# A change to a kernel

A Trainium2 kernel in Tile for eight cores. Each change is traced through the code before it is run; then its result is given, and at the end why.

## The inputs

From the reference program:

~~~python
D_MODEL = 1024
BATCH = 1
SEQ = 1024
DEPTH = 2
ROPE_THETA = 10000.0
QBLOCK = 128
NORM_EPS = 1e-6
NEG_INF = -1e30
MLA_HEADS = 8
MLA_Q_LORA = 384
MLA_KV_LORA = 256
MLA_NOPE = 64
MLA_ROPE = 32
MLA_V = 64
SWA_HEADS = 8
SWA_KV_HEADS = 2
SWA_HD = 64
SWA_WINDOW = 128
DIFF_HEADS = 4
DIFF_HD = 64
FOX_HEADS = 8
FOX_HD = 64
FORGET_BIAS_MEAN = 3.0
EVEN_WIDTH = MLA_HEADS * MLA_V + SWA_HEADS * SWA_HD
ODD_WIDTH = DIFF_HEADS * 2 * DIFF_HD + FOX_HEADS * FOX_HD
EVEN_SPLITS = [MLA_Q_LORA, MLA_KV_LORA, MLA_ROPE, SWA_HEADS * SWA_HD,
               SWA_KV_HEADS * SWA_HD, SWA_KV_HEADS * SWA_HD, EVEN_WIDTH]
ODD_SPLITS = [DIFF_HEADS * 2 * DIFF_HD, DIFF_HEADS * 2 * DIFF_HD, DIFF_HEADS * 2 * DIFF_HD,
              FOX_HEADS * FOX_HD, FOX_HEADS * FOX_HD, FOX_HEADS * FOX_HD, FOX_HEADS, ODD_WIDTH]
EVEN_IN = sum(EVEN_SPLITS)
ODD_IN = sum(ODD_SPLITS)
kernel_name = 'hybrid_mla_swa_diff_fox_block'
_drawn_inputs = setup_float32
def setup_float32(seed: int = 0) -> dict:
    key = jax.random.key(0)
    ks = jax.random.split(key, 20)
    n_even = (DEPTH + 1) // 2
    n_odd = DEPTH // 2
    def nrm(k, shape, std):
        return std * jax.random.normal(k, shape, jnp.float32)
    return {
        'x': nrm(ks[0], (BATCH, SEQ, D_MODEL), 1.0),
        'c': nrm(ks[1], (BATCH, D_MODEL), 1.0),
        'w_ada': nrm(ks[2], (DEPTH, D_MODEL, 3 * D_MODEL), 0.5 * D_MODEL ** -0.5),
        'b_ada': nrm(ks[3], (DEPTH, 3 * D_MODEL), 0.01),
        'g_pre': 1.0 + nrm(ks[4], (DEPTH, D_MODEL), 0.02),
        'g_post': 1.0 + nrm(ks[5], (DEPTH, D_MODEL), 0.02),
        'ev_w_in': nrm(ks[6], (n_even, D_MODEL, EVEN_IN), D_MODEL ** -0.5),
        'ev_q_norm': 1.0 + nrm(ks[7], (n_even, MLA_Q_LORA), 0.02),
        'ev_kv_norm': 1.0 + nrm(ks[8], (n_even, MLA_KV_LORA), 0.02),
        'ev_w_uq': nrm(ks[9], (n_even, MLA_Q_LORA, MLA_HEADS * (MLA_NOPE + MLA_ROPE)), MLA_Q_LORA ** -0.5),
        'ev_w_ukv': nrm(ks[10], (n_even, MLA_KV_LORA, MLA_HEADS * (MLA_NOPE + MLA_V)), MLA_KV_LORA ** -0.5),
        'ev_sinks': nrm(ks[11], (n_even, SWA_HEADS), 0.5),
        'ev_w_out': nrm(ks[12], (n_even, EVEN_WIDTH, D_MODEL), EVEN_WIDTH ** -0.5),
        'od_w_in': nrm(ks[13], (n_odd, D_MODEL, ODD_IN), D_MODEL ** -0.5),
        'od_forget_bias': FORGET_BIAS_MEAN + nrm(ks[14], (n_odd, FOX_HEADS), 0.5),
        'od_lambda': nrm(ks[15], (n_odd, 4, DIFF_HD), 0.1),
        'od_subln': 1.0 + nrm(ks[16], (n_odd, 2 * DIFF_HD), 0.02),
        'od_w_out': nrm(ks[17], (n_odd, ODD_WIDTH, D_MODEL), ODD_WIDTH ** -0.5),
    }
def setup_float32(seed=0):
    import zlib
    import numpy as np
    out = dict(_drawn_inputs(seed))
    spreads = {}
    factors = {'b_ada': 3.006,
     'g_pre': 5.278,
     'g_post': 6.526,
     'ev_q_norm': 8.0,
     'ev_kv_norm': 8.0,
     'ev_sinks': 8.0,
     'od_subln': 8.0}
    for name, (base, spread) in spreads.items():
        noise = np.random.default_rng([zlib.crc32(name.encode()), seed]).standard_normal(out[name].shape)
        drawn = base * np.exp(spread * noise) if base else spread * noise
        out[name] = __import__('jax').numpy.asarray(drawn.astype(out[name].dtype))
    for name, factor in factors.items():
        out[name] = (out[name] * factor).astype(out[name].dtype)
    return out
def setup_inputs():
    return {k: jnp.asarray(v).astype(jnp.bfloat16) for k, v in setup_float32(0).items()}
~~~

## The kernel

This version passes the check below. Parts that the changes do not touch are left out, as marked.

~~~python
import math
import numpy as np
import ml_dtypes
from concourse import mybir
import concourse.bass as bass
from concourse.replica_groups import get_cc_xor_peer_info
BF = mybir.dt.bfloat16
F16 = mybir.dt.float16
F32 = mybir.dt.float32
AX = mybir.AxisListType
ALU = mybir.AluOpType
ACTF = mybir.ActivationFunctionType
GROUPS = [list(range(8))]
SEQ = 1024
NEG = -1e30
EPS = 1e-6
LAM_INIT = 0.8 - 0.6 * math.exp(-0.3 * 1)
CAUSAL = [[7], [0, 1], [6], [2], [5], [3], [4]]
WINDOW = [[0, 1], [2, 3], [4, 5], [6, 7]]
def input_shard_spec():
    ax = ("core_a", "core_b", "hbm")
    return {
        "w_ada": (None, None, ax),
        "b_ada": (None, ax),
    }
def _rope(dim):
# ... lines 27 to 40 left out
    ident = np.eye(128, dtype=np.float16)
    upper = np.triu(np.ones((128, 128), np.float32))
    return trig, cb, ident, upper
def kernel(tc, ins, outs):
    nc = tc.nc
    V, A, G, T, S = nc.vector, nc.scalar, nc.gpsimd, nc.tensor, nc.sync
# ... lines 47 to 53 left out
    with tc.sbuf_pool(name="per", bufs=1) as per, tc.sbuf_pool(name="wk", bufs=2) as wk, \
# ... lines 55 to 58 left out
        def P(shape, dt, name, tag=None):
            return per.tile(shape, dt, name=name, tag=tag or name)
        def W(shape, dt, tag, bufs=None):
            return wk.tile(shape, dt, tag=tag, name=tag, **({} if bufs is None else {"bufs": bufs}))
        def pS(shape, dt=F32):
            return psS.tile(shape, dt, tag="s", name="s")
        def pT(shape, dt=F32):
            return psT.tile(shape, dt, tag="st", name="st")
        def pO(shape, dt=F32):
            return psO.tile(shape, dt, tag="op", name="op")
        def pF(shape, dt=F32):
            return psF.tile(shape, dt, tag="fl", name="fl")
        mod0 = P([128, 8, 3], F32, "mod0")
        mod1 = P([128, 8, 3], F32, "mod1")
        rM = P([128, 8, 322], F16, "rM")
        rS = P([128, 8, 322], F16, "rS")
        rD = P([128, 8, 386], F16, "rD")
        rF = P([128, 8, 324], F16, "rF")
        oM = P([128, 8, 64], F16, "oM")
        oS = P([128, 8, 64], F16, "oS")
        oD = P([128, 8, 128], F16, "oD")
        oF = P([128, 8, 64], F16, "oF")
        xall = P([128, 8, 1024], BF, "xall")
        cw = P([8, 128], BF, "cw")
        S.dma_start(out=cw[:], in_=ins["c"].rearrange("b (k p) -> (b k) p", p=128))
        id8 = P([8, 8], BF, "id8")
        S.dma_start(out=id8[:], in_=id8_d[:])
        wada0 = P([128, 8, 384], BF, "wada0", "wada")
        S.dma_start(out=wada0[:], in_=ins["w_ada"][0].rearrange("(k p) n -> p k n", p=128))
        bv = P([6, 128], BF, "bv")
        S.dma_start(out=bv[:], in_=ins["b_ada"].rearrange("l (k p) -> (l k) p", p=128))
        cb = P([128, 640], BF, "cb")
        S.dma_start(out=cb[:], in_=cb_d[:])
        identB = cb[:, 0:128]
        xo = P([128, 1024], BF, "xo")
        S.dma_start(out=xo[:], in_=ins["x"][0][bass.ds(pid * 128, 128), :])
        ident = P([128, 128], F16, "ident")
        S.dma_start(out=ident[:], in_=ident_d[:])
        gv = P([32, 128], BF, "gv")
        S.dma_start(out=gv[0:16, :], in_=ins["g_pre"].rearrange("l (k p) -> (l k) p", p=128))
        S.dma_start(out=gv[16:32, :], in_=ins["g_post"].rearrange("l (k p) -> (l k) p", p=128))
        trig = P([128, 384], F32, "trig")
        S.dma_start(out=trig[:], in_=trig_d[bass.ds(pid * 128, 128), :])
        latn = P([128, 640], BF, "latn")
        S.dma_start(out=latn[:, 0:384], in_=ins["ev_q_norm"][0:1, :].broadcast_to([128, 384]))
        S.dma_start(out=latn[:, 384:640], in_=ins["ev_kv_norm"][0:1, :].broadcast_to([128, 256]))
# ... lines 105 to 109 left out
        w0g = P([128, 8, 1024], BF, "w0g", "T3")
        wo0 = P([128, 8, 1024], BF, "wo0", "T4")
        wo0d = ins["ev_w_out"][0].rearrange("(k p) n -> p k n", p=128)
        w1d = ins["od_w_in"][0].rearrange("(k p) n -> p k n", p=128)
        w1qk = P([128, 8, 1024], BF, "w1qk")
        wff = P([128, 8, 8], BF, "wff")
        w1f = xall
        nsk = P([128, 1], F32, "nsk")
        sinkb = P([128, 1], BF, "sinkb")
        sinkf = P([128, 1], F32, "sinkf")
# ... lines 120 to 134 left out
        def rsqrt(ss, n, tag):
            width = ss[0].shape[1]
            r = W([128, width], F32, tag)
            t = W([128, width], F32, tag + "t")
            if len(ss) == 2:
                V.scalar_tensor_tensor(t[:], ss[0], n * EPS, ss[1], op0=ALU.add, op1=ALU.add)
            else:
                V.tensor_scalar(t[:], ss[0], n * EPS, None, op0=ALU.add)
            G.tensor_tensor(r[:], t[:], mhalf[:, 0:width], op=ALU.pow)
            return r
# ... lines 145 to 149 left out
        with cc_cm as cc:
            sems = list(cc.sems)
            def after(load, trigger):
                tc.add_manual_dep(load.ins, trigger.ins.name,
                                  mybir.DependencyInfo(mybir.DependencyClass.Sync, mybir.DependencyReason.DATA),
                                  reason="exchange before bulk load")
            def warm_pe(n, pool=None):
                ps = (pool or pF)([128, 512])
                for _ in range(n):
                    T.matmul(ps[:], wz[:, 0:128], wz[:], start=True, stop=True)
            def a2a(dst, src, parts=None):
                sem = sems.pop(0)
                inc = 0
                for p, a, b in parts or [(128, 0, dst.shape[2])]:
                    inc += cc.remote_dma_broadcast_einops(dst[0:p, :, a:b], src[0:p, :, a:b], remote_sem=sem,
                                                          rearrange="R p S f -> S p R f")
                cc.wait_inc(sem, inc, acquire=[dst[:]])
            def allgather(dst, src):
                sem = sems.pop(0)
                inc = cc.remote_dma_broadcast_einops(dst[:], src[:], remote_sem=sem, repeat="R p f -> S p R f")
                cc.wait_inc(sem, inc, acquire=[dst[:]])
            warm_pe(3)
            cps = pO([128, 8], BF)
# ... lines 173 to 184 left out
            def ada_mm(wa, ps):
                for c in range(3):
                    for k in range(8):
                        T.matmul(ps[:, c, :], wa[:, k, c * 128:(c + 1) * 128], cond[:, k, :],
                                 start=(k == 0), stop=(k == 7))
            def ada_send(l, dst, ps):
                m = P([128, 3], F32, f"modme{l}")
                tmp = W([128, 3], F32, "adat")
                V.tensor_tensor(tmp[:], ps[:, :, 0], bcol[:, 3 * l:3 + 3 * l], op=ALU.add)
                last = V.tensor_tensor(m[:], ps[:, :, 1], tmp[:], op=ALU.add)
                allgather(dst, m)
                return last
# ... lines 197 to 218 left out
            A.activation(jk[:, 0:512], xo[:, 0:512], ACTF.Square, accum_out=ssx[:, 0:1])
            V.scalar_tensor_tensor(jk[:, 512:1024], xo[:, 512:1024], 1.0, xo[:, 512:1024], op0=ALU.mult, op1=ALU.mult, accum_out=ssx[:, 1:2])
            r0 = rsqrt([ssx[:, 0:1], ssx[:, 1:2]], 1024, "r0")
            id32 = W([128, 128], F32, "gt")
            V.tensor_scalar(id32[:], ident[:], 32.0, None, op0=ALU.mult)
            gps = pO([128, 32], BF)
            T.transpose(gps[:], gv[:], identB[0:32, 0:32])
            V.tensor_copy(gcol[:], gps[:])
# ... lines 227 to 251 left out
            KO = [0, 4, 1, 5, 2, 6, 3, 7]
            gpr = {}
            def gate_cols(l, modf):
                gc = W([128, 8], F32, "gc")
                G.tensor_tensor(gc[:], modf[:, 16:24], gcol[:, 16 + 8 * l:24 + 8 * l], op=ALU.mult)
                gb = W([128, 8, 128], F16, "gb", bufs=1)
                G.tensor_scalar(gb[:], gc[:].unsqueeze(2).broadcast_to([128, 8, 128]), 32.0, None, op0=ALU.mult)
                gpr[l] = (gb, P([128, 1024], F16, f"gp{l}", "GP"), [])
            def gate_mm(l, b):
                ps = pF([128, 512])
                for k in range(4):
                    T.matmul(ps[:, k * 128:(k + 1) * 128], gpr[l][0][:, 4 * b + k, :], ident[:], start=True, stop=True)
                gpr[l][2].append(ps)
            def gate_ev(l, b):
                A.activation(gpr[l][1][:, b * 512:(b + 1) * 512], gpr[l][2][b][:], ACTF.Identity)
            def proj(ps, lhs, w, a, b, order=None):
                n = w.shape[1]
                order = order or list(range(n))
                for k in order:
                    T.matmul(ps, lhs[:, k, :], w[:, k, a:b], start=(k == order[0]), stop=(k == order[-1]))
# ... lines 272 to 334 left out
            def kT_mm(g):
                for h in range(4):
                    for k in range(2):
                        T.matmul(kTp[g][:, h, :], wkv4[:, k, 4 * g + h, 0:64], latT[:, 3 + k, :], start=(k == 0), stop=(k == 1))
# ... lines 339 to 375 left out
            def pairs_T(zr, H):
                tp = pT([128, H // 2, 128], F16)
                for b in range(H // 2):
                    T.transpose(tp[:, b, :], zr[:, 2 * b:2 * b + 2, :].rearrange("p h d -> p (h d)"), ident[:])
                return tp
            def swa_q():
                tp = pairs_T(zrq, 8)
                sS2 = sS[0:64].rearrange("p (b e) f -> p b e f", e=2)
                A.activation(sS2[:, :, 0, 0:128], tp[0:64], ACTF.Identity)
                A.activation(sS2[:, :, 1, 0:128], tp[64:128], ACTF.Identity)
                rot_k()
            def swa_k():
                tp = pairs_T(zrk, 2)
                for g in range(2):
                    s_ready = A.activation(sS[0:64, 4 * g:4 * g + 4, 128:256], tp[g * 64:(g + 1) * 64].broadcast_to([64, 4, 128]), ACTF.Identity)
                a2a(rS, sS, [(64, 0, 256), (128, 256, 322)])
                after(S.dma_start(out=wada1[:], in_=ins["w_ada"][1].rearrange("(k p) n -> p k n", p=128)), s_ready)
                S.dma_start(out=wo0[:, 0:4, :], in_=wo0d[:, 0:4, :])
                S.dma_start(out=wo0[:, 4:8, :], in_=wo0d[:, 4:8, :])
                gate_cols(0, modf0)
            class Item:
                def __init__(self, blocks, r, arow, naug, qaug, voff, dv, window, emit, after=None):
                    self.blocks, self.r, self.arow, self.naug = blocks, r, arow, naug
                    self.qaug, self.voff, self.dv, self.window, self.emit, self.after = qaug, voff, dv, window, emit, after
                    self.keys = [(i, j) for i in blocks for j in range(max(i - 1, 0) if window else 0, i + 1)]
                    self.i0, self.m = blocks[0], len(blocks)
                def s(self):
                    self.sp = [pS([128, 512]) for _ in range(0, len(self.keys), 4)]
                    red = W([128, 2], F32, "red", bufs=4)
                    todo = []
                    pos = 0
                    for i in self.blocks:
                        js = [j for i_, j in self.keys if i_ == i]
                        for b in range(0, len(js), 4):
                            e = min(b + 4, len(js))
                            t = self.sp[(pos + b) // 4]
                            o = (pos + b) % 4 * 128
                            last = e == len(js)
                            w = (e - b) * 128
                            T.matmul(t[:, o:o + w], self.r[:, i, 0:128], self.r[:, js[b]:js[b] + e - b, 128:256],
                                     start=True, stop=not last)
                            if last:
                                mw = 256 if self.window and len(js) == 2 else 128
                                T.matmul(t[:, o + w - mw:o + w], identB, cb[:, 384 - mw:384], start=False, stop=True)
                            todo.append((i, t, o, w))
                        pos += len(js)
                    direct = not self.window and len(self.keys) <= 4
                    if self.window and len(self.keys) == 4:
                        V.tensor_reduce(red[:], self.sp[0][:].rearrange("p (m k) -> p m k", m=2), axis=AX.X, op=ALU.max, negate=True)
                    else:
                        for n, (i, t, o, w) in enumerate(todo):
                            V.tensor_reduce(self.qaug[:, i, 0:1] if direct else red[:, n:n + 1], t[:, o:o + w],
                                            axis=AX.X, op=ALU.max, negate=True)
                    if self.window:
                        V.tensor_tensor(self.qaug[:, self.i0:self.i0 + self.m, 0], red[:, 0:self.m], nsk[:].broadcast_to([128, self.m]), op=ALU.min)
                    elif not direct:
                        V.tensor_tensor(self.qaug[:, self.i0, 0:1], red[:, 0:1], red[:, 1:2], op=ALU.min)
                def row(self):
                    a, b = self.arow, self.arow + self.naug
                    for n, i in enumerate(self.blocks):
                        T.matmul(self.sp[0][a:b, n * 128:(n + 1) * 128], self.qaug[:, i, :], ident[:], start=True, stop=True)
                    A.activation(self.r[a:b, self.i0:self.i0 + self.m, 0:128],
                                 self.sp[0][a:b, 0:self.m * 128].rearrange("p (m q) -> p m q", m=self.m), ACTF.Identity)
                    if self.window:
                        self.se = W([128, 2], F32, "se", bufs=4)
                        A.activation(self.se[:, 0:self.m], self.qaug[:, self.i0:self.i0 + self.m, 0], ACTF.Exp, bias=sinkf[:])
                def st(self):
                    self.pe = []
                    for b in range(0, len(self.keys), 4):
                        ks = self.keys[b:b + 4]
                        t = pT([128, 4, 128])
                        for n, (i, j) in enumerate(ks):
                            mask = 512 if j == i else 384 if self.window else None
                            T.matmul(t[:, n, :], self.r[:, j, 128:256], self.r[:, i, 0:128], start=True, stop=mask is None)
                            if mask is not None:
                                T.matmul(t[:, n, :], identB, cb[:, mask:mask + 128], start=False, stop=True)
                        p = W([128, 4, 128], BF, "pe", bufs=6)
                        A.activation(p[:, 0:len(ks), :], t[:, 0:len(ks), :], ACTF.Exp)
                        self.pe.append(p)
                def pv(self):
                    m, dv = self.m, self.dv
                    op = pO([128, m, dv + 1])
                    for n, i in enumerate(self.blocks):
                        mine = [(c, j) for c, (i_, j) in enumerate(self.keys) if i_ == i]
                        for c, j in mine:
                            T.matmul(op[:, n, :], self.pe[c // 4][:, c % 4, :], self.r[:, j, self.voff:self.voff + dv + 1],
                                     start=(c == mine[0][0]), stop=(c == mine[-1][0]))
                    den = op[:, :, dv]
                    if self.window:
                        d = W([128, 2], F32, "den")
                        V.tensor_tensor(d[:, 0:m], den, self.se[:, 0:m], op=ALU.add)
                        den = d[:, 0:m]
                    rec = W([128, 2], F32, "rec", bufs=4)
                    V.reciprocal(rec[:, 0:m], den)
                    V.tensor_tensor(self.emit[:, self.i0:self.i0 + m, :], op[:, :, 0:dv],
                                    rec[:, 0:m].unsqueeze(2).broadcast_to([128, m, dv]), op=ALU.mult)
                    if self.after:
                        self.after()
            def pipeline(items, fillers):
                n = len(items)
                for t in range(-2, n + 1):
                    if t + 2 < n:
                        items[t + 2].s()
                    if 0 <= t + 1 < n:
                        items[t + 1].row()
                    if 0 <= t < n:
                        items[t].st()
                    if 0 <= t - 1 < n:
                        items[t - 1].pv()
                    if fillers:
                        for f in fillers.pop(0):
                            f()
                for fs in fillers:
                    for f in fs:
                        f()
            def gate_part(sg, lhs, w, c, n=256):
                box = {}
                def mm():
                    box["z"] = zg = pF([128, n])
                    proj(zg[:], lhs, w, c, c + n)
                def th():
                    box["t"] = t = W([128, n], F32, "gt")
                    A.activation(t[:], box["z"][:], ACTF.Tanh, scale=0.5)
                def ev():
                    V.scalar_tensor_tensor(sg[:, c:c + n], box["t"][:], 1.0, box["z"][:], op0=ALU.add, op1=ALU.mult)
                return mm, th, ev
            def out_T(og, ogT, tiles):
                tp = pT([128, 4, 128], F16)
                for n, k in enumerate(tiles):
                    T.transpose(tp[:, n, :], og[:, k * 128:(k + 1) * 128], ident[:])
                A.activation(ogT[:, tiles[0]:tiles[0] + 4, :], tp[:], ACTF.Identity)
            def out_mm(y, ogT, wo, tiles, first, last):
                for h in range(2):
                    for n, k in enumerate(tiles):
                        T.matmul(y[h][:], ogT[:, k, :], wo[:, k, h * 512:(h + 1) * 512],
                                 start=(first and n == 0), stop=(last and n == 3))
# ... lines 512 to 517 left out
            ogT0 = P([128, 8, 128], F16, "ogT0", "OGT")
            box = {}
            def sent_m():
                a2a(oM, osM)
                after(S.dma_start(out=w1qk[:, :, 0:512], in_=w1d[:, :, 0:512]), cc.last_trigger)
            def sent_s():
                box["w1v"] = w1v = P([128, 8, 1024], BF, "w1v", "T3")
                a2a(oS, osS)
                after(S.dma_start(out=w1qk[:, :, 512:1024], in_=w1d[:, :, 512:1024]), cc.last_trigger)
                S.dma_start(out=w1v[:, :, 0:512], in_=w1d[:, :, 1024:1536])
                for c in range(0, 1024, 512):
                    S.dma_start(out=w1f[:, :, c:c + 512], in_=w1d[:, :, 1536 + c:2048 + c])
                S.dma_start(out=wff[:], in_=w1d[:, :, 3072:3080])
                S.dma_start(out=w1v[:, :, 512:1024], in_=w1d[:, :, 2560:3072])
            def ada1_mm():
                box["aps"] = pF([128, 3, 2])
                ada_mm(wada1, box["aps"])
            def og0_m():
                V.scalar_tensor_tensor(og0[:, 0:512], oM[:].rearrange("p h d -> p (h d)"), 0.5, sg0[:, 0:512], op0=ALU.mult, op1=ALU.mult)
                out_T(og0, ogT0, [0, 1, 2, 3])
            def y0_m():
                box["y0"] = [pF([128, 512]) for _ in range(2)]
                out_mm(box["y0"], ogT0, wo0, [0, 1, 2, 3], True, False)
            its = [Item(b, rM, 96, 1, qaM, 256, 64, False, osM) for b in CAUSAL]
            its[-1].after = sent_m
            its += [Item(b, rS, 64, 1, qaS, 256, 64, True, osS) for b in WINDOW]
            its[-1].after = sent_s
            gm = [gate_part(sg0, h0, w0g, c) for c in range(0, 1024, 256)]
            fills = [[swa_q], [swa_k], [gm[0][0]], [gm[0][1], gm[1][0]], [gm[0][2], gm[1][1], gm[2][0]],
                     [gm[1][2], gm[2][1], gm[3][0]], [gm[2][2], gm[3][1], ada1_mm],
                     [gm[3][2], lambda: ada_send(1, mod1, box["aps"]), lambda: gate_mm(0, 0)],
                     [lambda: gate_ev(0, 0), lambda: gate_mm(0, 1)], [lambda: gate_ev(0, 1)], [], [og0_m], [y0_m]]
            pipeline(its, fills)
            y0 = box["y0"]
            def post_norm(y, gp):
                ss = W([128, 2], F32, "sy")
                jk = W([128, 1024], BF, "junk", bufs=1)
                yg = W([128, 1024], F32, "yg", bufs=1)
                for h in range(2):
                    sl = slice(h * 512, (h + 1) * 512)
                    A.activation(jk[:, sl], y[h][:], ACTF.Square, accum_out=ss[:, h:h + 1])
                    V.tensor_tensor(yg[:, sl], y[h][:], gp[:, sl], op=ALU.mult)
                return yg, rsqrt([ss[:, 0:1], ss[:, 1:2]], 1024, "ry")
# ... lines 561 to 622 left out
            def fox_ev(n, z):
                for e in range(2):
                    dst, src = sF2[:, :, e, n * 128:(n + 1) * 128], z[64 * e:64 * e + 64]
                    if n == 0:
                        A.activation(dst, src, ACTF.Copy, scale=0.125)
                    else:
                        V.tensor_copy(dst, src)
            def d_qk(n):
                tp = pairs_T(zrs[n], 8)
                A.activation(sD2[:, :, 0, n * 128:(n + 1) * 128], tp[0:64], ACTF.Identity)
                return A.activation(sD2[:, :, 1, n * 128:(n + 1) * 128], tp[64:128], ACTF.Identity)
# ... lines 634 to 651 left out
            fl = W([128, 8], F32, "fl")
            A.activation(fl[:], fe[:], ACTF.Ln, bias=1.0)
            A.activation(warm[:], warm[:], ACTF.Tanh)
            fmn = W([128, 8], F32, "fmn")
            V.tensor_scalar(fmn[:], fx[:], 0.0, None, op0=ALU.min)
            fox_ev(1, zfk)
            zv = pS([128, 512])
            proj(zv[:], h1, w1v, 512, 1024)
            lf = W([128, 8], F32, "lf")
            V.tensor_tensor(lf[:], fmn[:], fl[:], op=ALU.subtract)
# ... lines 662 to 665 left out
            for k in range(0, 8, 4):
                after(S.dma_start(out=wo1[:, k:k + 4, :], in_=wo1d[:, k:k + 4, :]), f_ready)
            def fs_sum():
                lg = W([128, 8], F32, "lg")
                G.tensor_tensor(lg[:], rF[:, :, 322], rF[:, :, 323], op=ALU.add)
                pre = W([128, 8], F32, "pre", bufs=1)
                G.memset(pre[:, 0:1], 0.0)
                for j in range(1, 8):
                    G.tensor_tensor(pre[:, j:j + 1], pre[:, j - 1:j], lg[:, j - 1:j], op=ALU.add)
                box["lg"], box["pre"] = lg, pre
            def fs_mm():
                box["fps"] = fps = pF([128, 8])
                T.matmul(fps[:], upper[:], box["lg"][:], start=True, stop=False)
                T.matmul(fps[:], ones32[:], box["pre"][:], start=False, stop=True)
                V.tensor_scalar(kaug[:, :, 1], fps[:], -1.0, None, op0=ALU.mult)
                V.scalar_tensor_tensor(kaug[:, :, 2], fps[:], -1.0, kaug[:, :, 1], op0=ALU.mult, op1=ALU.subtract)
            def fs_row(b):
                def run():
                    kap = pF([128, 4, 128])
                    for j in range(4):
                        T.matmul(kap[64:67, j, :], kaug[:, 4 * b + j, :], ident[:], start=True, stop=True)
                    A.activation(rF[64:67, 4 * b:4 * b + 4, 128:256], kap[64:67], ACTF.Identity)
                return run
            osD = P([128, 8, 128], F16, "osD")
            osF = P([128, 8, 64], F16, "osF")
            qaD = P([128, 8, 1], F16, "qaD")
            sg1 = P([128, 1024], F16, "sg1", "SG")
            og1 = P([128, 1024], F16, "og1", "OG")
            ogT1 = P([128, 8, 128], F16, "ogT1", "OGT")
            its = [Item(b, rD, 64, 1, qaD, 256, 128, False, osD) for b in CAUSAL]
            its[-1].after = lambda: a2a(oD, osD)
            its += [Item(b, rF, 64, 3, qaF, 256, 64, False, osF) for b in CAUSAL]
            its[-1].after = lambda: a2a(oF, osF)
            nlam = P([128, 1], F32, "nlam")
            def lam():
                lt = W([128, 2, 64], F32, "lt", bufs=1)
                lp4 = lamp[:].rearrange("p (a b d) -> p a b d", a=2, b=2)
                V.tensor_tensor(lt[:], lp4[:, :, 0, :], lp4[:, :, 1, :], op=ALU.mult)
                ls = W([128, 2], F32, "ls")
                V.tensor_reduce(ls[:], lt[:], axis=AX.X, op=ALU.add)
                le = W([128, 2], F32, "le")
                A.activation(le[:], ls[:], ACTF.Exp)
                V.tensor_scalar(nlam[:], le[:, 1:2], le[:, 0:1], -LAM_INIT, op0=ALU.subtract, op1=ALU.add)
            sgd = P([128, 4, 128], F16, "sgd")
            def fill_sgd():
                G.tensor_tensor(sgd[:], sg1[:, 0:512].rearrange("p (h d) -> p h d", h=4),
                                sublc[:].unsqueeze(1).broadcast_to([128, 4, 128]), op=ALU.mult)
            def d_combine():
                o4 = oD[:].rearrange("p (h e) f -> p h e f", e=2)
                od = W([128, 4, 128], F32, "od", bufs=1)
                V.scalar_tensor_tensor(od[:], o4[:, :, 1, :], nlam[:], o4[:, :, 0, :], op0=ALU.mult, op1=ALU.add)
                sqd = W([128, 4, 128], F32, "yg", bufs=1)
                G.tensor_tensor(sqd[:], od[:], od[:], op=ALU.mult)
                box["od"], box["sqd"] = od, sqd
            def d_norm():
                ssd = W([128, 4], F32, "ssd")
                V.tensor_reduce(ssd[:], box["sqd"][:], axis=AX.X, op=ALU.add)
                box["rd"] = rsqrt([ssd[:]], 128, "rd")
            def d_scale():
                for h in range(4):
                    V.scalar_tensor_tensor(og1[:, h * 128:(h + 1) * 128], box["od"][:, h, :], box["rd"][:, h:h + 1], sgd[:, h, :], op0=ALU.mult, op1=ALU.mult)
            def y1_d():
                box["y1"] = [pF([128, 512]) for _ in range(2)]
                out_mm(box["y1"], ogT1, wo1, [0, 1, 2, 3], True, False)
            gm = [gate_part(sg1, h1, w1g, c) for c in range(0, 1024, 256)]
            fills = [[gm[0][0]], [lam, gm[0][1], gm[1][0]], [gm[0][2], gm[1][1], fs_sum], [gm[1][2], fs_mm], [fs_row(0), fs_row(1), fill_sgd],
                     [gm[2][0]], [gm[2][1], gm[3][0]], [gm[2][2], gm[3][1], lambda: gate_mm(1, 0)], [gm[3][2], lambda: gate_ev(1, 0), lambda: gate_mm(1, 1)],
                     [lambda: gate_ev(1, 1)], [], [d_combine], [d_norm], [d_scale], [lambda: out_T(og1, ogT1, [0, 1, 2, 3])], [y1_d]]
            pipeline(its, fills)
            y1 = box["y1"]
            V.scalar_tensor_tensor(og1[:, 512:1024].rearrange("p (h d) -> p h d", h=8), oF[:], 0.5,
                                   sg1[:, 512:1024].rearrange("p (h d) -> p h d", h=8), op0=ALU.mult, op1=ALU.mult)
            out_T(og1, ogT1, [4, 5, 6, 7])
            out_mm(y1, ogT1, wo1, [4, 5, 6, 7], False, True)
            yg, r = post_norm(y1, gpr[1][1])
# ... lines 741 to 744 left out
            for arm in tc.SwitchCoreId([mybir.EngineType.Pool], n=128):
                rank = arm.logical % 8
                for sl, sem in zip(cols, recv):
# ... lines 748 to 751 left out
                    else:
                        total = sum(bin(get_cc_xor_peer_info(arm.logical + r_, r_).peer_dma_mask).count("1") for r_ in range(1, 8))
                        cc.wait_inc(sem, total, acquire=[xall[:, 1:8, sl]])
            od_ = outs[0][0].rearrange("(r p) d -> p r d", p=128)
            for sl in cols:
                after(S.dma_start(out=od_[:, :, sl], in_=xall[:, :, sl]), x2_ready)
~~~

## The check

Each version is built for the chip and then run in the instruction-level simulator with its race detector on. The run must end, and the outputs must be finite and agree with the reference within bounds. A version can fail by a data race, a semaphore race, a deadlock, NaN or inf, wrong values, a read of memory that it has not written, or a refusal by the build. The simulator fills memory that was never written with NaN and refuses most reads of bytes that still belong to an earlier tile. Tile gives a tile its slot at its first write; tiles of one tag take their slots in the order in which the code first writes them, while other ready work may be reordered; a deadlock over slots is found when the kernel is built.

## Change 1, to the kernel above

~~~diff
--- before.py
+++ after.py
@@ -15,8 +15,7 @@
 NEG = -1e30
 EPS = 1e-6
 LAM_INIT = 0.8 - 0.6 * math.exp(-0.3 * 1)
-CAUSAL = [[7], [0, 1], [6], [2], [5], [3], [4]]
-WINDOW = [[0, 1], [2, 3], [4, 5], [6, 7]]
+LOW, MID, TOP = [0, 1, 2, 3], [4, 5], [6, 7]
 def input_shard_spec():
     ax = ("core_a", "core_b", "hbm")
     return {
@@ -219,7 +218,7 @@
             A.activation(jk[:, 0:512], xo[:, 0:512], ACTF.Square, accum_out=ssx[:, 0:1])
             V.scalar_tensor_tensor(jk[:, 512:1024], xo[:, 512:1024], 1.0, xo[:, 512:1024], op0=ALU.mult, op1=ALU.mult, accum_out=ssx[:, 1:2])
             r0 = rsqrt([ssx[:, 0:1], ssx[:, 1:2]], 1024, "r0")
-            id32 = W([128, 128], F32, "gt")
+            id32 = W([128, 128], F32, "gt", bufs=1)
             V.tensor_scalar(id32[:], ident[:], 32.0, None, op0=ALU.mult)
             gps = pO([128, 32], BF)
             T.transpose(gps[:], gv[:], identB[0:32, 0:32])
@@ -383,7 +382,6 @@
                 sS2 = sS[0:64].rearrange("p (b e) f -> p b e f", e=2)
                 A.activation(sS2[:, :, 0, 0:128], tp[0:64], ACTF.Identity)
                 A.activation(sS2[:, :, 1, 0:128], tp[64:128], ACTF.Identity)
-                rot_k()
             def swa_k():
                 tp = pairs_T(zrk, 2)
                 for g in range(2):
@@ -391,110 +389,110 @@
                 a2a(rS, sS, [(64, 0, 256), (128, 256, 322)])
                 after(S.dma_start(out=wada1[:], in_=ins["w_ada"][1].rearrange("(k p) n -> p k n", p=128)), s_ready)
                 S.dma_start(out=wo0[:, 0:4, :], in_=wo0d[:, 0:4, :])
-                S.dma_start(out=wo0[:, 4:8, :], in_=wo0d[:, 4:8, :])
                 gate_cols(0, modf0)
-            class Item:
-                def __init__(self, blocks, r, arow, naug, qaug, voff, dv, window, emit, after=None):
-                    self.blocks, self.r, self.arow, self.naug = blocks, r, arow, naug
-                    self.qaug, self.voff, self.dv, self.window, self.emit, self.after = qaug, voff, dv, window, emit, after
-                    self.keys = [(i, j) for i in blocks for j in range(max(i - 1, 0) if window else 0, i + 1)]
-                    self.i0, self.m = blocks[0], len(blocks)
-                def s(self):
-                    self.sp = [pS([128, 512]) for _ in range(0, len(self.keys), 4)]
-                    red = W([128, 2], F32, "red", bufs=4)
-                    todo = []
-                    pos = 0
-                    for i in self.blocks:
-                        js = [j for i_, j in self.keys if i_ == i]
+            def tiled(pieces):
+                tiles = []
+                for p in sorted(pieces, key=lambda p: -len(p[2])):
+                    for t in tiles:
+                        if sum(len(q[2]) for q in t) + len(p[2]) <= 4:
+                            t.append(p)
+                            break
+                    else:
+                        tiles.append([p])
+                return tiles
+            class Att:
+                def __init__(self, r, arow, naug, qaug, voff, dv, window, emit):
+                    self.r, self.arow, self.naug = r, arow, naug
+                    self.qaug, self.voff, self.dv, self.window, self.emit = qaug, voff, dv, window, emit
+                    self.se, self.p = {}, {}
+                def keys(self, i):
+                    return list(range(max(i - 1, 0) if self.window else 0, i + 1))
+                def s(self, blocks):
+                    i0, m = blocks[0], len(blocks)
+                    wide = not self.window and len(self.keys(blocks[-1])) > 4
+                    red = W([128, 4], F32, "red", bufs=4)
+                    pieces = []
+                    for i in blocks:
+                        js = self.keys(i)
                         for b in range(0, len(js), 4):
-                            e = min(b + 4, len(js))
-                            t = self.sp[(pos + b) // 4]
-                            o = (pos + b) % 4 * 128
-                            last = e == len(js)
-                            w = (e - b) * 128
-                            T.matmul(t[:, o:o + w], self.r[:, i, 0:128], self.r[:, js[b]:js[b] + e - b, 128:256],
-                                     start=True, stop=not last)
-                            if last:
+                            pieces.append((i, b // 4, js[b:b + 4]))
+                    tiles = tiled(pieces)
+                    def one(tile):
+                        t = pS([128, 512])
+                        o, todo = 0, []
+                        for i, c, js in tile:
+                            w = len(js) * 128
+                            diag = js[-1] == i
+                            T.matmul(t[:, o:o + w], self.r[:, i, 0:128], self.r[:, js[0]:js[-1] + 1, 128:256],
+                                     start=True, stop=not diag)
+                            if diag:
                                 mw = 256 if self.window and len(js) == 2 else 128
                                 T.matmul(t[:, o + w - mw:o + w], identB, cb[:, 384 - mw:384], start=False, stop=True)
-                            todo.append((i, t, o, w))
-                        pos += len(js)
-                    direct = not self.window and len(self.keys) <= 4
-                    if self.window and len(self.keys) == 4:
-                        V.tensor_reduce(red[:], self.sp[0][:].rearrange("p (m k) -> p m k", m=2), axis=AX.X, op=ALU.max, negate=True)
-                    else:
-                        for n, (i, t, o, w) in enumerate(todo):
-                            V.tensor_reduce(self.qaug[:, i, 0:1] if direct else red[:, n:n + 1], t[:, o:o + w],
-                                            axis=AX.X, op=ALU.max, negate=True)
+                            todo.append((i - i0 + c * m, o, w))
+                            o += w
+                        if len(todo) == 2 and todo[0][2] == todo[1][2] and todo[1][0] == todo[0][0] + 1:
+                            todo = [(todo[0][0], 0, o, 2)]
+                        for n, o, w, *two in todo:
+                            m2 = two[0] if two else 1
+                            direct = not (wide or self.window)
+                            dst = self.qaug[:, i0 + n:i0 + n + m2, 0] if direct else red[:, n:n + m2]
+                            V.tensor_reduce(dst, t[:, o:o + w].rearrange("p (m k) -> p m k", m=m2), axis=AX.X, op=ALU.max, negate=True)
+                    def last(tile):
+                        one(tile)
+                        if self.window:
+                            V.tensor_tensor(self.qaug[:, i0:i0 + m, 0], red[:, 0:m], nsk[:].broadcast_to([128, m]), op=ALU.min)
+                        elif wide:
+                            V.tensor_tensor(self.qaug[:, i0:i0 + m, 0], red[:, 0:m], red[:, m:2 * m], op=ALU.min)
+                    return [lambda t=t: one(t) for t in tiles[:-1]] + [lambda: last(tiles[-1])]
+                def row(self, blocks):
+                    a, b, i0, m = self.arow, self.arow + self.naug, blocks[0], len(blocks)
+                    t = pS([128, 512])
+                    for n, i in enumerate(blocks):
+                        T.matmul(t[a:b, n * 128:(n + 1) * 128], self.qaug[:, i, :], ident[:], start=True, stop=True)
+                    A.activation(self.r[a:b, i0:i0 + m, 0:128], t[a:b, 0:m * 128].rearrange("p (m q) -> p m q", m=m), ACTF.Identity)
                     if self.window:
-                        V.tensor_tensor(self.qaug[:, self.i0:self.i0 + self.m, 0], red[:, 0:self.m], nsk[:].broadcast_to([128, self.m]), op=ALU.min)
-                    elif not direct:
-                        V.tensor_tensor(self.qaug[:, self.i0, 0:1], red[:, 0:1], red[:, 1:2], op=ALU.min)
-                def row(self):
-                    a, b = self.arow, self.arow + self.naug
-                    for n, i in enumerate(self.blocks):
-                        T.matmul(self.sp[0][a:b, n * 128:(n + 1) * 128], self.qaug[:, i, :], ident[:], start=True, stop=True)
-                    A.activation(self.r[a:b, self.i0:self.i0 + self.m, 0:128],
-                                 self.sp[0][a:b, 0:self.m * 128].rearrange("p (m q) -> p m q", m=self.m), ACTF.Identity)
-                    if self.window:
-                        self.se = W([128, 2], F32, "se", bufs=4)
-                        A.activation(self.se[:, 0:self.m], self.qaug[:, self.i0:self.i0 + self.m, 0], ACTF.Exp, bias=sinkf[:])
-                def st(self):
-                    self.pe = []
-                    for b in range(0, len(self.keys), 4):
-                        ks = self.keys[b:b + 4]
+                        self.se[i0] = W([128, 4], F32, "se", bufs=2)
+                        A.activation(self.se[i0][:, 0:m], self.qaug[:, i0:i0 + m, 0], ACTF.Exp, bias=sinkf[:])
+                def st(self, blocks):
+                    ks = [(i, j) for i in blocks for j in self.keys(i)]
+                    def one(part):
                         t = pT([128, 4, 128])
-                        for n, (i, j) in enumerate(ks):
+                        for n, (i, j) in enumerate(part):
                             mask = 512 if j == i else 384 if self.window else None
                             T.matmul(t[:, n, :], self.r[:, j, 128:256], self.r[:, i, 0:128], start=True, stop=mask is None)
                             if mask is not None:
                                 T.matmul(t[:, n, :], identB, cb[:, mask:mask + 128], start=False, stop=True)
                         p = W([128, 4, 128], BF, "pe", bufs=6)
-                        A.activation(p[:, 0:len(ks), :], t[:, 0:len(ks), :], ACTF.Exp)
-                        self.pe.append(p)
-                def pv(self):
-                    m, dv = self.m, self.dv
+                        A.activation(p[:, 0:len(part), :], t[:, 0:len(part), :], ACTF.Exp)
+                        for n, key in enumerate(part):
+                            self.p[key] = p[:, n, :]
+                    return [lambda b=b: one(ks[b:b + 4]) for b in range(0, len(ks), 4)]
+                def pv(self, blocks):
+                    m, dv, i0 = len(blocks), self.dv, blocks[0]
                     op = pO([128, m, dv + 1])
-                    for n, i in enumerate(self.blocks):
-                        mine = [(c, j) for c, (i_, j) in enumerate(self.keys) if i_ == i]
-                        for c, j in mine:
-                            T.matmul(op[:, n, :], self.pe[c // 4][:, c % 4, :], self.r[:, j, self.voff:self.voff + dv + 1],
-                                     start=(c == mine[0][0]), stop=(c == mine[-1][0]))
+                    for n, i in enumerate(blocks):
+                        js = self.keys(i)
+                        for j in js:
+                            T.matmul(op[:, n, :], self.p[i, j], self.r[:, j, self.voff:self.voff + dv + 1],
+                                     start=(j == js[0]), stop=(j == js[-1]))
                     den = op[:, :, dv]
                     if self.window:
-                        d = W([128, 2], F32, "den")
-                        V.tensor_tensor(d[:, 0:m], den, self.se[:, 0:m], op=ALU.add)
+                        d = W([128, 4], F32, "den")
+                        V.tensor_tensor(d[:, 0:m], den, self.se[i0][:, 0:m], op=ALU.add)
                         den = d[:, 0:m]
-                    rec = W([128, 2], F32, "rec", bufs=4)
+                    rec = W([128, 4], F32, "rec", bufs=4)
                     V.reciprocal(rec[:, 0:m], den)
-                    V.tensor_tensor(self.emit[:, self.i0:self.i0 + m, :], op[:, :, 0:dv],
+                    V.tensor_tensor(self.emit[:, i0:i0 + m, :], op[:, :, 0:dv],
                                     rec[:, 0:m].unsqueeze(2).broadcast_to([128, m, dv]), op=ALU.mult)
-                    if self.after:
-                        self.after()
-            def pipeline(items, fillers):
-                n = len(items)
-                for t in range(-2, n + 1):
-                    if t + 2 < n:
-                        items[t + 2].s()
-                    if 0 <= t + 1 < n:
-                        items[t + 1].row()
-                    if 0 <= t < n:
-                        items[t].st()
-                    if 0 <= t - 1 < n:
-                        items[t - 1].pv()
-                    if fillers:
-                        for f in fillers.pop(0):
-                            f()
-                for fs in fillers:
-                    for f in fs:
-                        f()
-            def gate_part(sg, lhs, w, c, n=256):
+            def gate_part(sg, lhs, w, c, n=512):
                 box = {}
-                def mm():
-                    box["z"] = zg = pF([128, n])
-                    proj(zg[:], lhs, w, c, c + n)
+                def mm(k0, k1):
+                    if k0 == 0:
+                        box["z"] = pF([128, n])
+                    for k in range(k0, k1):
+                        T.matmul(box["z"][:], lhs[:, k, :], w[:, k, c:c + n], start=(k == 0), stop=(k == 7))
                 def th():
-                    box["t"] = t = W([128, n], F32, "gt")
+                    box["t"] = t = W([128, n], F32, "gt", bufs=1)
                     A.activation(t[:], box["z"][:], ACTF.Tanh, scale=0.5)
                 def ev():
                     V.scalar_tensor_tensor(sg[:, c:c + n], box["t"][:], 1.0, box["z"][:], op0=ALU.add, op1=ALU.mult)
@@ -519,11 +517,12 @@
             box = {}
             def sent_m():
                 a2a(oM, osM)
-                after(S.dma_start(out=w1qk[:, :, 0:512], in_=w1d[:, :, 0:512]), cc.last_trigger)
+                after(S.dma_start(out=wo0[:, 4:8, :], in_=wo0d[:, 4:8, :]), cc.last_trigger)
             def sent_s():
                 box["w1v"] = w1v = P([128, 8, 1024], BF, "w1v", "T3")
                 a2a(oS, osS)
-                after(S.dma_start(out=w1qk[:, :, 512:1024], in_=w1d[:, :, 512:1024]), cc.last_trigger)
+                after(S.dma_start(out=w1qk[:, :, 0:512], in_=w1d[:, :, 0:512]), cc.last_trigger)
+                S.dma_start(out=w1qk[:, :, 512:1024], in_=w1d[:, :, 512:1024])
                 S.dma_start(out=w1v[:, :, 0:512], in_=w1d[:, :, 1024:1536])
                 for c in range(0, 1024, 512):
                     S.dma_start(out=w1f[:, :, c:c + 512], in_=w1d[:, :, 1536 + c:2048 + c])
@@ -538,16 +537,71 @@
             def y0_m():
                 box["y0"] = [pF([128, 512]) for _ in range(2)]
                 out_mm(box["y0"], ogT0, wo0, [0, 1, 2, 3], True, False)
-            its = [Item(b, rM, 96, 1, qaM, 256, 64, False, osM) for b in CAUSAL]
-            its[-1].after = sent_m
-            its += [Item(b, rS, 64, 1, qaS, 256, 64, True, osS) for b in WINDOW]
-            its[-1].after = sent_s
-            gm = [gate_part(sg0, h0, w0g, c) for c in range(0, 1024, 256)]
-            fills = [[swa_q], [swa_k], [gm[0][0]], [gm[0][1], gm[1][0]], [gm[0][2], gm[1][1], gm[2][0]],
-                     [gm[1][2], gm[2][1], gm[3][0]], [gm[2][2], gm[3][1], ada1_mm],
-                     [gm[3][2], lambda: ada_send(1, mod1, box["aps"]), lambda: gate_mm(0, 0)],
-                     [lambda: gate_ev(0, 0), lambda: gate_mm(0, 1)], [lambda: gate_ev(0, 1)], [], [og0_m], [y0_m]]
-            pipeline(its, fills)
+            mla = Att(rM, 96, 1, qaM, 256, 64, False, osM)
+            swa = Att(rS, 64, 1, qaS, 256, 64, True, osS)
+            (mm0, th0, ev0), (mm1, th1, ev1) = (gate_part(sg0, h0, w0g, c) for c in (0, 512))
+            for f in mla.s(LOW):
+                f()
+            swa_q()
+            mla.row(LOW)
+            sA, sB, tL, tA, tB = mla.s(TOP), mla.s(MID), mla.st(LOW), mla.st(TOP), mla.st(MID)
+            sA[0]()
+            rot_k()
+            sA[1]()
+            tL[0]()
+            tL[1]()
+            sA[2]()
+            tL[2]()
+            swa_k()
+            sA[3]()
+            mm0(0, 4)
+            mla.pv(LOW)
+            mm0(4, 8)
+            sB[0]()
+            mla.row(TOP)
+            sB[1]()
+            th0()
+            tA[0]()
+            tA[1]()
+            sB[2]()
+            mm1(0, 2)
+            tA[2]()
+            mm1(2, 4)
+            tA[3]()
+            mm1(4, 6)
+            mla.row(MID)
+            mla.pv(TOP)
+            mm1(6, 8)
+            tB[0]()
+            ev0()
+            sW, sX, tW, tX = swa.s(LOW), swa.s(MID + TOP), swa.st(LOW), swa.st(MID + TOP)
+            sW[0]()
+            tB[1]()
+            sW[1]()
+            tB[2]()
+            th1()
+            swa.row(LOW)
+            mla.pv(MID)
+            sent_m()
+            sX[0]()
+            sX[1]()
+            tW[0]()
+            tW[1]()
+            swa.row(MID + TOP)
+            ev1()
+            swa.pv(LOW)
+            ada1_mm()
+            tX[0]()
+            tX[1]()
+            gate_mm(0, 0)
+            swa.pv(MID + TOP)
+            sent_s()
+            ada_send(1, mod1, box["aps"])
+            gate_ev(0, 0)
+            gate_mm(0, 1)
+            gate_ev(0, 1)
+            og0_m()
+            y0_m()
             y0 = box["y0"]
             def post_norm(y, gp):
                 ss = W([128, 2], F32, "sy")
@@ -655,7 +709,7 @@
             fmn = W([128, 8], F32, "fmn")
             V.tensor_scalar(fmn[:], fx[:], 0.0, None, op0=ALU.min)
             fox_ev(1, zfk)
-            zv = pS([128, 512])
+            zv = pO([128, 512])
             proj(zv[:], h1, w1v, 512, 1024)
             lf = W([128, 8], F32, "lf")
             V.tensor_tensor(lf[:], fmn[:], fl[:], op=ALU.subtract)
@@ -674,14 +728,14 @@
                     G.tensor_tensor(pre[:, j:j + 1], pre[:, j - 1:j], lg[:, j - 1:j], op=ALU.add)
                 box["lg"], box["pre"] = lg, pre
             def fs_mm():
-                box["fps"] = fps = pF([128, 8])
+                box["fps"] = fps = pS([128, 8])
                 T.matmul(fps[:], upper[:], box["lg"][:], start=True, stop=False)
                 T.matmul(fps[:], ones32[:], box["pre"][:], start=False, stop=True)
                 V.tensor_scalar(kaug[:, :, 1], fps[:], -1.0, None, op0=ALU.mult)
                 V.scalar_tensor_tensor(kaug[:, :, 2], fps[:], -1.0, kaug[:, :, 1], op0=ALU.mult, op1=ALU.subtract)
             def fs_row(b):
                 def run():
-                    kap = pF([128, 4, 128])
+                    kap = pS([128, 4, 128])
                     for j in range(4):
                         T.matmul(kap[64:67, j, :], kaug[:, 4 * b + j, :], ident[:], start=True, stop=True)
                     A.activation(rF[64:67, 4 * b:4 * b + 4, 128:256], kap[64:67], ACTF.Identity)
@@ -692,10 +746,8 @@
             sg1 = P([128, 1024], F16, "sg1", "SG")
             og1 = P([128, 1024], F16, "og1", "OG")
             ogT1 = P([128, 8, 128], F16, "ogT1", "OGT")
-            its = [Item(b, rD, 64, 1, qaD, 256, 128, False, osD) for b in CAUSAL]
-            its[-1].after = lambda: a2a(oD, osD)
-            its += [Item(b, rF, 64, 3, qaF, 256, 64, False, osF) for b in CAUSAL]
-            its[-1].after = lambda: a2a(oF, osF)
+            dif = Att(rD, 64, 1, qaD, 256, 128, False, osD)
+            fox = Att(rF, 64, 3, qaF, 256, 64, False, osF)
             nlam = P([128, 1], F32, "nlam")
             def lam():
                 lt = W([128, 2, 64], F32, "lt", bufs=1)
@@ -727,11 +779,86 @@
             def y1_d():
                 box["y1"] = [pF([128, 512]) for _ in range(2)]
                 out_mm(box["y1"], ogT1, wo1, [0, 1, 2, 3], True, False)
-            gm = [gate_part(sg1, h1, w1g, c) for c in range(0, 1024, 256)]
-            fills = [[gm[0][0]], [lam, gm[0][1], gm[1][0]], [gm[0][2], gm[1][1], fs_sum], [gm[1][2], fs_mm], [fs_row(0), fs_row(1), fill_sgd],
-                     [gm[2][0]], [gm[2][1], gm[3][0]], [gm[2][2], gm[3][1], lambda: gate_mm(1, 0)], [gm[3][2], lambda: gate_ev(1, 0), lambda: gate_mm(1, 1)],
-                     [lambda: gate_ev(1, 1)], [], [d_combine], [d_norm], [d_scale], [lambda: out_T(og1, ogT1, [0, 1, 2, 3])], [y1_d]]
-            pipeline(its, fills)
+            (mm0, th0, ev0), (mm1, th1, ev1) = (gate_part(sg1, h1, w1g, c) for c in (0, 512))
+            sL, sA, sB, tL, tA, tB = (f(g) for f in (dif.s, dif.st) for g in (LOW, TOP, MID))
+            for f in sL:
+                f()
+            mm0(0, 4)
+            dif.row(LOW)
+            mm0(4, 8)
+            sA[0]()
+            sA[1]()
+            tL[0]()
+            tL[1]()
+            th0()
+            sA[2]()
+            tL[2]()
+            sA[3]()
+            fs_sum()
+            mm1(0, 4)
+            dif.pv([0, 1])
+            dif.row(TOP)
+            mm1(4, 8)
+            sB[0]()
+            dif.pv([2, 3])
+            sB[1]()
+            tA[0]()
+            tA[1]()
+            sB[2]()
+            fs_mm()
+            tA[2]()
+            tA[3]()
+            th1()
+            lam()
+            dif.row(MID)
+            dif.pv(TOP)
+            fs_row(0)()
+            fs_row(1)()
+            ev0()
+            fill_sgd()
+            tB[0]()
+            tB[1]()
+            tB[2]()
+            sL, sA, sB, tL, tA, tB = (f(g) for f in (fox.s, fox.st) for g in (LOW, TOP, MID))
+            sL[0]()
+            sL[1]()
+            dif.pv(MID)
+            a2a(oD, osD)
+            sL[2]()
+            ev1()
+            gate_mm(1, 0)
+            fox.row(LOW)
+            sA[0]()
+            gate_ev(1, 0)
+            sA[1]()
+            tL[0]()
+            gate_mm(1, 1)
+            tL[1]()
+            sA[2]()
+            tL[2]()
+            sA[3]()
+            gate_ev(1, 1)
+            fox.pv(LOW)
+            fox.row(TOP)
+            sB[0]()
+            d_combine()
+            sB[1]()
+            tA[0]()
+            tA[1]()
+            sB[2]()
+            tA[2]()
+            d_norm()
+            tA[3]()
+            fox.row(MID)
+            fox.pv(TOP)
+            d_scale()
+            tB[0]()
+            tB[1]()
+            out_T(og1, ogT1, [0, 1, 2, 3])
+            tB[2]()
+            fox.pv(MID)
+            a2a(oF, osF)
+            y1_d()
             y1 = box["y1"]
             V.scalar_tensor_tensor(og1[:, 512:1024].rearrange("p (h d) -> p h d", h=8), oF[:], 0.5,
                                    sg1[:, 512:1024].rearrange("p (h d) -> p h d", h=8), op0=ALU.mult, op1=ALU.mult)
~~~

### Trace

1. Hunks in the diff's order.
   - `CAUSAL`/`WINDOW` become `LOW`, `MID`, `TOP`.
   - `id32` takes tag "gt" with `bufs=1`.
   - `rot_k()` leaves `swa_q`, and the second half of the `wo0` load leaves `swa_k`.
   - `Item`/`pipeline` become `tiled` and `Att` (pools pS, pT, pO; tags red, se, pe, den, rec).
   - `gate_part` goes to 512 columns with a split `mm` and "gt" `bufs=1`.
   - `sent_m`/`sent_s` load other weights.
   - Layer 0 gets an explicit sequence, and `ada_send` now follows `sent_s`.
   - `zv` goes from pS to pO, and `fps`/`kap` from pF to pS.
   - Layer 1 gets an explicit sequence with `dif` and `fox`.

2. `tiled` for causal LOW. The pieces have lengths 1, 2, 3, 4 for i=0..3. Sorted, i=3 fills a tile, i=2 opens one, i=1 opens a third (3+2>4), and i=0 joins i=2. That is three tiles, matching `sL[0..2]`. In tile [2,0], `todo` is (2,0,384),(0,384,128); the widths differ, so there are two reductions. `direct` holds (4 keys is not over 4), so they write `qaug[:,2:3,0]` and `qaug[:,0:1,0]`, each [128,1] from [128,1,w]. Shapes agree, and all four blocks get a maximum.

3. TOP: (6,0) 4, (7,0) 4, (7,1) 4, (6,1) 3 make four tiles, and `sA[0..3]` are called. The columns `i - i0 + c*m` are 0, 1, 3, 2. The final min takes `red[:,0:2]` with `red[:,2:4]`, so chunk 0 and chunk 1 meet for the same block. MID: (4,0) 4, (5,0) 4, then (5,1) 2 with (4,1) 1, which is three tiles and columns 0, 1, 3, 2. Every wide block has exactly two pieces, so no red column is unwritten. Pieces without the diagonal have `stop=True` and no mask; [4,5] for i=5 puts the 128-wide mask on its last block.

4. Window LOW: i=1, 2, 3 have 2 keys and i=0 has 1. The tiles are [1,2] and [3,0]. The first merges into (1,0,512,2) and writes `red[:,1:3]`; the second writes columns 3 and 0. MID+TOP gives [4,5],[6,7], columns 0:2 and 2:4. Two closures each, all called. The mask width is 128 for i=0 and 256 otherwise. `se` is stored under 0 and 4, and `pv` looks up 0 and 4.

5. Do two groups in one PSUM bank wipe each other? On trn2, the Trainium skill's PSUM page says a first matmul clears the written-bits of the whole bank on the quadrants it writes, but leaves the data. In `one`, the scores and mask of a piece finish before the next piece starts. In `pv`, all j of one block finish before the next n. `mm(0,4)` and `mm(4,8)` leave a group open, but `[128,512]` F32 is 2048 bytes, a full bank to itself. No open group shares a bank.

6. Bank sizes. `op` for four blocks of MLA, SWA or FOX is 4*65=260 floats. For `dif`, four blocks would be 4*129=516 and exceed 512; the code calls `dif.pv([0,1])` and `dif.pv([2,3])`, 258 each. `zv` in pO is 512 floats. Row tiles are 4*128=512. All fit one bank.

7. Order s, row, st, pv. Is any row written before its scores are read, or any `self.p` read before it is made?
   - MLA: row(TOP) follows `sA[3]`, row(MID) follows `sB[2]`; `tA` and `tB` follow their rows; each pv follows its last st.
   - SWA: row(LOW) after `sW[1]`, `tW` after it, pv after `tW[1]`; the second group likewise.
   - DIF and FOX: the same holds, and `fs_row(0)`, `fs_row(1)` precede `fox` `sL[0]`, so k rows 64..66 are written first.
   
   The key sets match: LOW has 10 keys in 3 parts, TOP 15 in 4, MID 11 in 3, so every `tL`, `tA`, `tB` call exists and covers every key.

8. "pe" has 6 slots. MLA uses 3, pv(LOW) frees them, then 4, pv(TOP), then 3. `tW[0]` comes after pv(MID). DIF: 3 for LOW, both pv calls before `tA[0]`, then 4, pv(TOP), then 3. FOX: `tL[0]` comes after `dif.pv(MID)`. Never more than 4 live.

9. pF in layer 0: `z0` and `z1` are both live until `ev0`, `ev1`. `ada1_mm` follows `ev1`; `gate_mm(0,0)` is the second; `gate_mm(0,1)` follows `ada_send` and `gate_ev(0,0)`. `y0` then takes two. The old order also needed two at once, for the two `y0` tiles. In layer 1, `fps` and `kap` have left pF, so `z0` and `z1` are the only two there until `ev0` and `ev1`. Nothing extra is held.

10. "gt" now has one slot. Layer 0 runs `th0`, `ev0`, `th1`, `ev1`, which is clean. Layer 1 runs `th0()`, later `th1()`, then `lam()`, `dif.row(MID)`, `dif.pv(TOP)`, two `fs_row`, then `ev0()`. So `th1` writes the second "gt" tile in code order before `ev0` reads the first. Is that a cycle?
    In strict queue order it would be: ScalarE holds at `th1`, the Exp in `lam` sits behind it, the VectorE op writing `nlam` needs that Exp, and `ev0` sits behind that.

11. The dependencies alone are different. `th1` needs the release of `t0`, which needs `ev0`. `ev0` reads only `t0` and `z0` (each `gate_part` has its own `box`) and writes `sg1[:,0:512]`, whose SG slot sg0 gives up after layer 0. Neither needs `th1` nor a later "gt" tile. Tile takes slots at first writes and may schedule other ready work ahead, so `ev0` can be placed before `th1` while the tag order th0, th1 is kept. There is no real cycle, though this is the thinnest place.

12. `rot_k()` now comes after `mla.s(LOW)`, `mla.row(LOW)` and `sA[0]`, and still before `swa_k`, which reads `zrk`. Its body and its source tile are not printed (`rotate` is left out), so whether it holds a PSUM slot cannot be settled from the printed lines. Consumer order is right.

13. Semaphores and loads. Each exchange pops its own semaphore; the order of pops changes to oM, oS, mod1, identically on all cores. `mod1` has its own destination tile. `wo0[:,4:8]` is loaded in `sent_m`, while `y0_m` reads only `wo0[:,0:4]`, and later reads are tracked. `w1v` takes T3 after the last `w0g` read in `mm1(6,8)`, which precedes `sent_s`. `og0_m` needs sg0 columns 0:512, produced whole by `ev0`; `fill_sgd` comes after `ev0`; `d_combine` comes after the oD exchange and `lam`.

14. `zv` in pO: its consumers are in left-out lines, and the next printed pO tile is `dif.pv([0,1])`, later in order. New operands: VectorE reductions from PSUM into F16 SBUF by max, a kind the old direct path used; each takes one PSUM input. SBUF growth is a few floats, since "gt" goes from 2*1 KiB to 1*2 KiB.

15. Weighing: indices, masks, group flags, slot lifetimes and exchange order all close. The riskiest new access is the write of the second "gt" tile by `th1()` ahead of `ev0()`; it is closed by `ev0` depending only on `box["t"]`, `box["z"]` and `sg1`, so the scheduler can place it first. A slot deadlock there or around `rot_k` is the residual risk. The forecast is a pass.

Verdict before the run: it passes the check (chance of passing: 75 in 100).

### Result

The version deadlocked.

~~~text
concourse.bass_interp.DeadlockException: Deadlock detected!
Tile gt_1346 (needed by I-1347, InstActivation from kernel.py::496) is waiting for a slot of tag 'gt' (without tag= or offset=, a tile's tag is its name) of pool 'wk' (bufs=1); all of that tag's slots are held by gt_1239.
If the tiles on a line above must be live at the same time, raise bufs= for their tag or give some of them another tag.
Core 0, ins I-1353, InstActivation from kernel.py::759 deadlocked waiting for instruction I-1347, InstActivation from kernel.py::496 to start in instruction I-1353
Core 0, ins I-1354, InstTensorScalarPtr from kernel.py::760 deadlocked waiting for instruction I-1353, InstActivation from kernel.py::759 to complete in instruction I-1354
Core 0, ins I-1358, InstActivation from kernel.py::452 deadlocked waiting for instruction I-1353, InstActivation from kernel.py::759 to start in instruction I-1358
Core 0, ins I-1376, InstReciprocal from kernel.py::484 deadlocked waiting for instruction I-1354, InstTensorScalarPtr from kernel.py::760 to start in instruction I-1376
Core 0, ins I-1377, InstTensorTensor from kernel.py::485 deadlocked waiting for instruction I-1376, InstReciprocal from kernel.py::484 to complete in instruction I-1377
Core 0, ins I-1383, InstActivation from kernel.py::741 deadlocked waiting for instruction I-1358, InstActivation from kernel.py::452 to start in instruction I-1383
Core 0, ins I-1389, InstActivation from kernel.py::741 deadlocked waiting for instruction I-1383, InstActivation from kernel.py::741 to start in instruction I-1389
Core 0, ins I-1390, InstTensorScalarPtr from kernel.py::498 deadlocked waiting for instruction I-1377, InstTensorTensor from kernel.py::485 to start in instruction I-1390
Core 0, ins I-1391, InstTensorTensor from kernel.py::763 deadlocked waiting for instruction I-1390, InstTensorScalarPtr from kernel.py::498 to complete in instruction I-1391
Core 0, ins I-1393, InstMatmult from kernels/tile_own_b35e6229
~~~

## Trying a fix

Step 10 found this. `gt_1346` is the tile of `th1()` (I-1347), and `gt_1239` that of `th0()`. Its reader `ev0()` is I-1390, queued behind I-1377, I-1376 and I-1354. The one slot needs `ev0()` before `th1()`, as in layer 0. The message is cut.

~~~diff
--- before.py
+++ after.py
@@ -809,4 +809,5 @@
             tA[2]()
             tA[3]()
+            ev0()
             th1()
             lam()
@@ -815,5 +816,4 @@
             fs_row(0)()
             fs_row(1)()
-            ev0()
             fill_sgd()
             tB[0]()
~~~

`ev0()` needs only the first tanh tile, `z0` and the slot of `sg0`, and the VectorE work now ahead of it needs nothing from `th1()`. Layer 1 then runs `th0`, `ev0`, `th1`, `ev1`, so one "gt" slot suffices and no space is added. `fill_sgd` still follows `ev0`. The remaining risk is a second fault that the cut message hid, such as slots of pools whose counts are not printed. A pass is likely. Chance of passing: 83 in 100.

The patched version passed the check.

The run confirms that `ev0()` ahead of `th1()` ends the deadlock and that no second fault was hidden; the patched version was not run on a chip. The patch cures the fault and keeps the single "gt" slot. It gives up nothing that one slot allowed: with a single "gt" slot the second tanh can never start before `ev0()` has read the first tile. Two slots for "gt" in both printed calls would take back that part of the change.

## Why change 1 failed

The rule that decides the case is in the message: inside this kernel's `tc.manual_schedule()` a later instruction of an engine waits for the earlier one "to start", so an instruction short of a slot holds back what the code writes after it on that engine, also work with no data need for it. The base kernel kept two "gt" slots, and its layer 1 fills put `gm[0][2]` before `gm[1][1]`.

On a chip. The build stops while the instructions are being ordered, so no program exists and nothing reaches a chip.

The trace in hindsight. Step 10 wrote out the real cycle. Step 11 then dropped it: "Neither needs `th1` nor a later "gt" tile", so "`ev0` can be placed before `th1`". That counted data dependencies only and took the check's "other ready work may be reordered" as a promise that Tile would lift `ev0` over the VectorE work written ahead of it.

The printed order was enough to see the risk: one slot, `th1()` written before `ev0()`, and between them the VectorE op that writes `nlam` from an Exp on the engine where `th1` waits. Layer 0, which the trace called clean, runs `ev0()` before `th1()`; that contrast marked the fault, and the patched version gives layer 1 the same order.

Step 15 repeats the false closure and calls the slot deadlock only a residual risk.

To carry over. When a tag has n slots, check that the readers of each tile are written before the first write of the tile n places later; with one slot that is the next tile. If they are not, follow the code order on the engines where `tc.manual_schedule()` fixes it: if every slot of the tag is held by a tile with a reader queued behind the blocked write, or behind an instruction that itself waits for work behind that write, that closes a cycle.
